# A change to a kernel

A Trainium2 kernel in raw Bass. Each change is traced through the code before it is run; then its result is given, and at the end why.

## The inputs

From the reference program:

~~~python
D_MODEL = 1024
BATCH = 1
SEQ = 1024
DEPTH = 1
DEC_BATCH = 8
DEC_SEQ = 4
PAST_LEN = 1024
PAGE_SIZE = 128
HEAD_DIM = 64
MIX_W = D_MODEL
ATT_W = MIX_W // 2
SB_HEADS = ATT_W // HEAD_DIM
SB_BIAS_INIT = -7.0
CONV_CH = MIX_W - ATT_W
CONV_WIDTH = 31
IN_W = 3 * ATT_W + 2 * CONV_CH
Q_BLOCK = 128
N_EXPERTS = 16
N_EXPERT_GROUPS = 4
EXPERTS_PER_GROUP = N_EXPERTS // N_EXPERT_GROUPS
TOP_K = 2
D_EXPERT = D_MODEL // 2
EPS = 1e-6
kernel_name = 'hymba_stickbreak_conformer_moe_step'
_drawn_inputs = setup_inputs
def setup_inputs(seed: int = 0) -> dict:
    key = jax.random.key(seed)
    ks = jax.random.split(key, 32)
    f32 = jnp.float32
    n_pages = PAST_LEN // PAGE_SIZE
    n_used = DEC_BATCH * n_pages
    n_pool = n_used + n_used // 4
    nrm = lambda k, shape, s: jax.random.normal(k, shape, f32) * s
    page_table = jax.random.permutation(ks[5], n_pool)[:n_used].reshape(DEC_BATCH, n_pages).astype(jnp.int32)
    return {
        'x_prompt': nrm(ks[0], (BATCH, SEQ, D_MODEL), 1.0),
        'x_sample': nrm(ks[1], (DEC_BATCH, DEC_SEQ, D_MODEL), 1.0),
        'cache_k': nrm(ks[2], (DEPTH, n_pool, PAGE_SIZE, SB_HEADS, HEAD_DIM), 1.0),
        'cache_v': nrm(ks[3], (DEPTH, n_pool, PAGE_SIZE, SB_HEADS, HEAD_DIM), 1.0),
        'state_conv': nrm(ks[4], (DEPTH, DEC_BATCH, CONV_WIDTH - 1, CONV_CH), 0.5),
        'page_table': page_table,
        'c_prompt': nrm(ks[6], (BATCH, D_MODEL), 1.0),
        'c_sample': nrm(ks[7], (DEC_BATCH, D_MODEL), 1.0),
        'w_ada': nrm(ks[8], (DEPTH, D_MODEL, 6 * D_MODEL), 0.5 * D_MODEL ** -0.5),
        'b_ada': nrm(ks[9], (DEPTH, 6 * D_MODEL), 0.02),
        'norm_mix': 1.0 + nrm(ks[10], (DEPTH, D_MODEL), 0.05),
        'norm_ffn': 1.0 + nrm(ks[11], (DEPTH, D_MODEL), 0.05),
        'w_in': nrm(ks[12], (DEPTH, D_MODEL, IN_W), D_MODEL ** -0.5),
        'q_norm': 1.0 + nrm(ks[13], (DEPTH, HEAD_DIM), 0.05),
        'k_norm': 1.0 + nrm(ks[14], (DEPTH, HEAD_DIM), 0.05),
        'sb_bias': SB_BIAS_INIT + nrm(ks[25], (DEPTH, SB_HEADS), 0.1),
        'conv_w': nrm(ks[15], (DEPTH, CONV_WIDTH, CONV_CH), CONV_WIDTH ** -0.5),
        'conv_b': nrm(ks[16], (DEPTH, CONV_CH), 0.02),
        'conv_ln_g': 1.0 + nrm(ks[17], (DEPTH, CONV_CH), 0.05),
        'conv_ln_b': nrm(ks[18], (DEPTH, CONV_CH), 0.02),
        'w_out': nrm(ks[19], (DEPTH, MIX_W, D_MODEL), MIX_W ** -0.5),
        'w_router': nrm(ks[20], (D_MODEL, N_EXPERTS), D_MODEL ** -0.5),
        'b_router': nrm(ks[21], (N_EXPERTS,), 0.01),
        'w_gate': nrm(ks[22], (DEPTH, N_EXPERTS, D_MODEL, D_EXPERT), D_MODEL ** -0.5),
        'w_up': nrm(ks[23], (DEPTH, N_EXPERTS, D_MODEL, D_EXPERT), D_MODEL ** -0.5),
        'w_down': nrm(ks[24], (DEPTH, N_EXPERTS, D_EXPERT, D_MODEL), D_EXPERT ** -0.5),
    }
def setup_inputs(seed=0):
    import zlib
    import numpy as np
    out = dict(_drawn_inputs(seed))
    spreads = {}
    factors = {'cache_k': 7.533,
     'cache_v': 5.912,
     'q_norm': 8.0,
     'sb_bias': 6.979,
     'conv_b': 5.156,
     'conv_ln_g': 4.128,
     'conv_ln_b': 8.0}
    for name, (base, spread) in spreads.items():
        noise = np.random.default_rng([zlib.crc32(name.encode()), seed]).standard_normal(out[name].shape)
        drawn = base * np.exp(spread * noise) if base else spread * noise
        out[name] = jnp.asarray(drawn.astype(out[name].dtype))
    for name, factor in factors.items():
        out[name] = (out[name] * factor).astype(out[name].dtype)
    return out
~~~

## The kernel

This version passes the check below. Parts that the changes do not touch are left out, as marked.

~~~python
from contextlib import ExitStack
import concourse.bass as bass
from concourse import mybir
F32 = mybir.dt.float32
BF16 = mybir.dt.bfloat16
I32 = mybir.dt.int32
ALU = mybir.AluOpType
ACT = mybir.ActivationFunctionType
AX_X = mybir.AxisListType.X
P = 128
EPS = 1e-6
NEG = -1.0e30
class Chain:
    def __init__(self, eng, sem):
        self.eng, self.sem, self.n = eng, sem, 0
    def put(self, ins):
        self.n += 1
        ins.then_inc(self.sem, 1)
    def wait(self, back=0):
        if self.n - back > 0:
            self.eng.wait_ge(self.sem, self.n - back)
    def reset(self):
        self.wait()
        self.eng.sem_clear(self.sem)
        self.n = 0
def decoder_step(nc, x_prompt, x_sample, cache_k, cache_v, state_conv, page_table, c_prompt, c_sample,
                 w_ada, b_ada, norm_mix, norm_ffn, w_in, q_norm, k_norm, sb_bias, conv_w, conv_b, conv_ln_g,
                 conv_ln_b, w_out, w_router, b_router, w_gate, w_up, w_down,
                 y_prompt, y_sample, new_k_prompt, new_v_prompt, new_conv_prompt,
                 new_k_sample, new_v_sample, new_conv_sample):
    SEQ, D = x_prompt.shape[1:]
# ... lines 32 to 37 left out
    CW, CC = conv_w.shape[1:]
    TAIL = CW - 1
    E, _, F = w_gate.shape[1:]
    EG = 4
    EPG = E // EG
    KD = D // P
# ... lines 44 to 47 left out
    NCH = CC // P
    NCHUNK = w_in.shape[2] // 512
    NADA = w_ada.shape[2] // D
    UR = P // 2
    MU = (2 * TOK + E * (UR - 1)) // UR
    UNITS_GROUP = (2 * TOK + E // EG * (UR - 1)) // UR
    MP = UNITS_GROUP + UNITS_GROUP % 2
    MT = MP + 4
    MB = MU // 2
    NC = MT + MB
    assert MB <= MP and UR <= NC and TOK // UR + 1 <= NC
    KF = F // P
    assert AW == 512 and CC == 512 and D == 1024 and PAGE == P and NS == 32 and F == 512
# ... lines 61 to 75 left out
    def rows_of(vec, parts, reps=1, width=None, offset=0):
        width = width or vec.shape[-1]
        return bass.AP(vec.tensor, vec.offset + offset, [[0, parts], [0, reps], [1, width]])
    ctx = ExitStack()
    with ctx:
        def sb(name, shape, dt=F32):
            return ctx.enter_context(nc.sbuf_tensor(name, shape, dt))
        def sem(name):
            return ctx.enter_context(nc.semaphore(name))
        big = sb("big", [P, 24576])
        mid = sb("mid", [P, 8192])
        low = sb("low", [P, 9400])
        cvT = sb("cvT", [P, NCH, TOK])
# ... lines 89 to 93 left out
        before = sb("before", [P, P], BF16)
# ... lines 95 to 100 left out
        cw = sb("cw", [P, NCH, 36])
# ... lines 102 to 112 left out
        idx = sb("idx", [P, MT, NIDX], I32)
        w_slot = sb("w_slot", [P, MT])
# ... lines 115 to 120 left out
        pass_exp = sb("pass_exp", [P, 2 * MT], I32)
# ... lines 122 to 137 left out
        NEB = 2
# ... lines 139 to 141 left out
        ex_col = sb("ex_col", [P, NEB], I32)
        eo_col = sb("eo_col", [P, NEB], I32)
        ew_slot = sb("ew_slot", [P, NEB])
# ... lines 145 to 150 left out
        bank = ctx.enter_context(nc.psum_tensor("bank", [P, 8, 512], F32))
# ... lines 152 to 176 left out
        glu_x = low[:, 0:NCH * GX].rearrange("p (c n) -> p c n", c=NCH)
        SX = TAIL + DS
        G0 = NCH * GX
        glu_s = low[:, G0:G0 + NCH * DB * SX].rearrange("p (c b n) -> p c b n", c=NCH, b=DB)
        B0 = G0 + NCH * DB * SX
        NLBUF = 3
        ada_late_sb = low[:, B0:B0 + NLBUF * D].rearrange("p (s n) -> p s n", s=NLBUF)
        modT = low[:, B0 + NLBUF * D:B0 + NLBUF * D + 4 * P].rearrange("p (w c n) -> p w c n", w=2, c=2)
        grow = low[:, B0 + NLBUF * D + 4 * P:B0 + NLBUF * D + 4 * P + AC]
        early_row = low[0:1, B0:B0 + 3 * D]
        ln_a = big[:, 15368:17416].rearrange("p (c n) -> p c n", c=NCH)
        ln_b = big[:, 12288:14336].rearrange("p (c n) -> p c n", c=NCH)
# ... lines 189 to 210 left out
        assert S0 + 1560 + P <= O0
# ... lines 212 to 218 left out
        v_pg = low[:, B0:B0 + NPG * AW].rearrange("p (g n) -> p g n", g=NPG)
# ... lines 220 to 224 left out
        assert 20008 + 2 * P <= O0 and NT * E <= 2 * P
        x1 = low[:, 0:3 * D].rearrange("p (t n) -> p t n", t=3)
        h2 = [low[:, 3 * D:4 * D], low[:, B0 + 3 * D:B0 + 4 * D]]
        mod2 = low[:, B0:B0 + 3 * D].rearrange("p (w n) -> p w n", w=3)
        gffn = h2[1]
        mod2_s = low[:, G0:G0 + 3 * AC].rearrange("p (w n) -> p w n", w=3)
        gffn_s = low[:, G0 + 3 * AC:G0 + 4 * AC]
        assert G0 >= 4 * D and G0 + 4 * AC <= B0 and B0 + 4 * D <= 9400
# ... lines 233 to 249 left out
        r_cmp = small(2 * MT * E)
        r_nt, r_end, r_from = small(E), small(E), small(E)
        r_gu, r_gm, r_half, r_cut, r_shift = small(EG), small(1), small(1), small(1), small(1)
        r_te, r_bu = small(2 * MT), small(MB)
        r_zero, r_ze = small(2, E), small(2)
        r_units = small(1)
        r_au = small(MT)
        r_slot, r_row, r_unit, r_up, r_w = (small(2 * NT) for _ in range(5))
        r_tok, r_far, r_smp, r_t2 = (small(MT) for _ in range(4))
        assert R0[0] <= 8192
# ... lines 260 to 280 left out
        b_unit = early(NBT, NEB)
        b_tok, b_far = early(NEB), early(NEB)
        assert EB0[0] <= 16384
# ... lines 284 to 288 left out
        b_id = early(NBT, 2, NEB, dt=BF16)
        b_at32 = early(NBT, P)
        b_tw = early(NBT, NEB)
# ... lines 292 to 297 left out
        assert EB0[0] <= 17416
        GONE = 32768.0
        at_row = low[:, 4 * D:4 * D + NT * UR].bitcast(BF16).rearrange("p (a n) -> p a n", n=UR)
        T0 = 4 * D + NT * UR
        tile_id = low[:, T0:T0 + NT * 3 * NC].bitcast(BF16).rearrange("p (a w n) -> p a w n", w=3, n=NC)
        T1 = T0 + NT * 3 * NC
        at_row32 = low[:, T1:T1 + 2 * NT * UR].rearrange("p (a n) -> p a n", n=UR)
        tile_w = low[:, T1 + 2 * NT * UR:T1 + 2 * NT * (UR + NC)].rearrange("p (a n) -> p a n", n=NC)
        assert T1 + 2 * NT * (UR + NC) <= 9400
        wts = big[:, :].rearrange("p (s n) -> p s n", s=2)
        wg_sb = wts[:, :, 0:4096].rearrange("p s (k n) -> p s k n", k=KD)
# ... lines 309 to 311 left out
        xe = big[:, 12288:12288 + NEB * D].rearrange("p (s n) -> p s n", s=NEB)
        xeT = big[:, 14336:14336 + NEB * D].rearrange("p (s k n) -> p s k n", s=NEB, k=KD)
        acte = xt[:, :, F:2 * F]
        acteT = cv_flat[:, 0:NEB * F].rearrange("p (s k n) -> p s k n", s=NEB, k=KF)
        ye = cv_flat[:, NEB * F:NEB * F + NEB * D].rearrange("p (s n) -> p s n", s=NEB)
        xg = mid[:, 0:2048].rearrange("p (s n) -> p s n", s=2)
        xgT = mid[:, 2048:4096].rearrange("p (s k n) -> p s k n", s=2, k=KD)
# ... lines 319 to 324 stand in the diff
        names = ("c_in const_in pool_const c_sig c_silu cT_ps cT_sb st_ps st_sb ada_used rows_done late_used "
                 "late_rows mod1_in modT_ps modT_sb qkw_in "
                 "x_sq x_var x_rstd h_ready hT_ps hT_sb mm_chunk sg_done glu_done qk_sq qk_var qk_rstd qk_scaled "
                 "qk_done v_done post_ps glu_sb q_sb k_sb qkT_st conv_st "
# ... lines 329 to 331 left out
                 "tok_ready col_ready exp_ready tiles_ready "
                 "xg_ps xgT_sb xgT_hi g_mm u_mm g_sig g_act act_done aT_ps aT_sb y_mm y_done x1_st "
                 "v_in dve_c pool_c").split()
        S = {n: sem(n) for n in names}
        first = ("x_sq x_var x_rstd h_ready hT_ps hT_sb mm_chunk sg_done glu_done qk_sq qk_var qk_rstd qk_scaled "
                 "qk_done v_done post_ps glu_sb q_sb").split()
        third = ("ln_mean ln_cent ln_sq ln_var ln_dv ln_std ln_norm ln_sig ln_done mod2_in mix_mm x1_tmp x1_done "
                 "x2_sq x2_var x2_rstd h2_done h2_ps").split()
        S |= {n: S[m] for n, m in zip(third, first, strict=True)}
        routing = {"z_ready": ("s_scan", DB), "mask_ready": ("s_a", DB), "rank_ready": ("s_at", DB),
                   "part_ready": ("s_keep", 2 * DB), "hot_ready": ("s_at_sb", 2 * DB),
                   "row32_ready": ("s_o_all", DB), "slots_done": ("s_o_ps", DB)}
# ... lines 344 to 351 left out
        N0 = {n: counted.get(m, NT) for n, m in zip(third, first, strict=True)}
        N0 |= {n: n0 for n, (_, n0) in (routing | merging).items()}
        ada_in = [sem(f"ada_in{i}") for i in range(NEARLY)]
        late_in = [sem(f"late_in{i}") for i in range(NLBUF)]
        brow_in = [sem(f"brow_in{i}") for i in range(2)]
        rows_stored = [sem(f"rows_stored{i}") for i in range(2)]
        x_in = [sem(f"x_in{i}") for i in range(2)]
        kv_st = [sem(f"kv_st{i}") for i in range(2)]
        stage_in = [sem(f"stage_in{i}") for i in range(2)]
# ... lines 361 to 371 left out
        e_w_in, E_W0 = ada_in[0:3], 16 + 16 * DB
        EARLY = 16
        x1_st, X1_ST0 = (S["x1_st"], S["qkw_in"], S["mod1_in"]), (16, 0, 32)
        K0 = 16
# ... lines 376 to 381 stand in the diff
        xb_in = [sem(f"xb_in{i}") for i in range(2)]
        xb_smp_in = [sem(f"xb_smp_in{i}") for i in range(2)]
        smp_st = [sem(f"smp_st{i}") for i in range(2)]
        grow_in = [sem(f"grow_in{i}") for i in range(2)]
        out_st = [sem(f"out_st{i}") for i in range(2)]
# ... lines 387 to 403 left out
        def settle(eng):
            eng.sem_inc(settled, 1)
# ... lines 406 to 416 left out
        assert NTP == 8 and NPG == 8 and DB == 8 and CYCLES == 2 * DB and KS == 2 * PAGE
# ... lines 418 to 423 left out
        assert all([SUB[3 * c + i][0] for i in range(3)] == [2 * c, 2 * c, 2 * c + 1] for c in range(CYCLES))
# ... lines 425 to 441 left out
        def _(sp):
# ... lines 443 to 448 left out
            def load_bias(w):
                sp.dma_start(brow[:, w % 2, :], bass.AP(b_ada.tensor, w * D, [[AC, 4], [0, NS], [1, AC]]))\
# ... lines 451 to 486 left out
            const(taps_in[0:CW, :], conv_w[0])
            const(taps_in[CW:CW + 1, :], conv_b)
            const(taps_in[CW + 1:CW + 2, :], conv_ln_g)
            const(taps_in[CW + 2:CW + 3, :], conv_ln_b)
# ... lines 491 to 494 left out
            const(bb[:, :], bass.AP(sb_bias.tensor, 0, [[0, P], [1, H]]))
            for j in range(4):
                const(bs[NS * j:NS * (j + 1), :], bass.AP(sb_bias.tensor, 0, [[1, H], [0, DS], [1, 1]]))
            const(pt[:, :], page_table.rearrange("b g -> (b g)").rearrange("(a n) -> a n", a=1))
            const(wr[:, :, :], w_router.rearrange("(k p) e -> p k e", p=P))
            const(br[:, :], bass.AP(b_router.tensor, 0, [[0, P], [1, E]]))
            const(qkw[:, 0, :], bass.AP(q_norm.tensor, 0, [[0, P], [1, HD]]))
            const(qkw[:, 1, :], bass.AP(k_norm.tensor, 0, [[0, P], [1, HD]]))
            assert n_const[0] == 16 * N_CONST
# ... lines 504 to 538 left out
            def store_sample():
# ... lines 540 to 544 left out
                for j in range(4):
                    sp.dma_start(bass.AP(new_conv_sample.tensor, (TAIL - DS) * CC + j * P,
# ... lines 547 to 553 left out
            def pages_of(b):
                return [sp.value_load(pt[0:1, bass.ds(b * NPG + g, 1)], min_val=0, max_val=NPOOL - 1) for g in range(NPG)]
            def load_keys(b, pages):
                for g in range(NPG):
                    sp.wait_ge(S["kt_ps"], 8 * b + g + 1)
                    sp.dma_start(k_pg[g], ck[bass.ds(pages[g], 1), :, :].rearrange("a p n -> (a p) n"))\
                        .then_inc(k_in[g], 16)
            def load_values(b, pages):
                sp.wait_ge(S["s_pv"], b + 1)
                for g in range(NPG):
                    sp.dma_start(v_pg[:, g, :], cv[bass.ds(pages[g], 1), :, :].rearrange("a p n -> (a p) n"))\
                        .then_inc(S["v_in"], 16)
                sp.wait_ge(kv_st[0], 32 * 5)
                sp.dma_start(v_new, vs_out[bass.ds(b * DS, DS), :]).then_inc(S["v_in"], 16)
            for t in range(NT):
# ... lines 569 to 574 left out
                loads = [None if m is None or m + NLBUF >= NLATE * KD else m + NLBUF for m in after]
                if loads[0] is not None:
# ... lines 577 to 586 left out
                for m in loads[1:]:
                    if m is not None:
# ... lines 589 to 631 left out
            for w in range(3):
                base = ((2, 4, 3)[w] - 2) * NS * D
                sp.dma_start(mod2[:, w, :], bass.AP(mods_d.tensor, base, [[0, P], [1, D]])).then_inc(S["mod2_in"], 16)
            sp.dma_start(gffn, bass.AP(norm_ffn.tensor, 0, [[0, P], [1, D]])).then_inc(S["mod2_in"], 16)
            sp.wait_ge(S["ln_sum"], N0["ln_sum"] + 2)
            for w in range(3):
                base = ((2, 4, 3)[w] - 2) * NS * D
                for j in range(4):
                    sp.dma_start(mod2_s[NS * j:NS * (j + 1), w, :],
                                 bass.AP(mods_d.tensor, base + D + AC * j, [[D, DB], [0, DS], [1, AC]]))\
                        .then_inc(S["mod2_in"], 16)
            sp.dma_start(gffn_s, bass.AP(norm_ffn.tensor, 0, [[AC, 4], [0, NS], [1, AC]])).then_inc(S["mod2_in"], 16)
            def load_early_expert(ws):
                for w in ws:
                    sp.dma_start((wg_sb, wu_sb, wd_sb)[w][:, 0, :, :],
                                 (w_gate, w_up, w_down)[w][0, bass.ds(chosen, 1), :, :].rearrange("a (k p) n -> p (a k) n", p=P))\
# ... lines 648 to 666 left out
            sp.dma_start(gate_row[:, 0, :], bass.AP(g2_d.tensor, 0, [[0, P], [1, D]])).then_inc(S["e_grow_in"], 16)
            sp.wait_ge(S["tiles_ready"], 1)
            def pass_experts(held, first, n):
                return [[sp.value_load(held[0:1, bass.ds(2 * (first + d) + x, 1)], min_val=0, max_val=E - 1)
                         for x in range(2)] for d in range(n)]
            def load_w(w_sb, w_d, arrived, new, held):
                for x in range(2):
                    src = w_d[0, bass.ds(new[x], 1), :, :].rearrange("a (k p) n -> p (a k) n", p=P)
                    if held[x] is None:
                        sp.dma_start(w_sb[:, x, :, :], src).then_inc(arrived[x], 16)
                    else:
                        sp.dma_start(w_sb[:, x, :, :], src, cond=new[x] != held[x]).then_inc(arrived[x], 16)
            e0, = pass_experts(zero_exp, 0, 1)
            held = sp.value_load(early_exp[0:1, 0:1], min_val=0, max_val=E - 1)
            for landed in e_w_in:
                sp.wait_ge(landed, E_W0 + 16)
            sp.wait_ge(S["e_gu"], N0["e_gu"] + 2 * NEB)
            load_w(wg_sb, w_gate, wg_in, e0, (held, None))
            load_w(wu_sb, w_up, wu_in, e0, (held, None))
            sp.dma_start(wd_sb[:, 1, :, :], w_down[0, bass.ds(e0[1], 1), :, :].rearrange("a (k p) n -> p (a k) n", p=P))\
                .then_inc(wd_in[1], 16)
            sp.wait_ge(S["tiles_ready"], 2)
            e1, e2 = pass_experts(first_exp, 1, 2)
# ... lines 690 to 711 stand in the diff
                    refill(2 * i + 1 + d, *e[d:d + 3])
            for x in range(2):
                for landed, last in ((wg_in, 48), (wu_in, 32), (wd_in, 32)):
                    sp.wait_ge(landed[x], 32 * pairs_used + last)
                    settle(sp)
        @block.gpsimd
        def _(pool):
# ... lines 719 to 731 left out
            for m in (identf, identb):
                ins = pool.affine_select(out=m[:, :], in_=m[:, :], compare_op=ALU.not_equal, fill=1.0, base=0,
                                         pattern=[[-1, P]], channel_multiplier=1)
                if m is identf:
# ... lines 736 to 742 left out
            for v, base, step in ((ramp_i[:, 0:NC], 0, 1), (ramp_i[:, NC:NC + EG], EG, -1),
# ... lines 744 to 748 left out
                                  (ramp_i[:, NC + EG + E + NCAP + 2 * NT + NG:], MT, 1)):
                pool.iota(v, pattern=[[step, v.shape[1]]], base=base, channel_multiplier=0)
# ... lines 751 to 788 left out
            t_smp = cv_tmp.rearrange("p (c b n) -> p c b n", c=NCH, b=DB)
            def per_channel(k):
                return cw[:, :, k:k + 1].unsqueeze(3).broadcast_to([P, NCH, DB, DS])
            c.put(pool.tensor_tensor(y_smp, glu_s[:, :, :, 0:DS], per_channel(0), ALU.mult))
            for tap in range(1, CW):
                c.put(pool.tensor_tensor(t_smp, glu_s[:, :, :, tap:tap + DS], per_channel(tap), ALU.mult))
# ... lines 795 to 797 left out
            c.put(pool.tensor_tensor(y_smp, y_smp, per_channel(CW), ALU.add))
# ... lines 799 to 819 left out
            def rows_at(col):
                return bass.IndirectOffsetOnAxis(ap=col, axis=0)
            for t in range(NT):
                pool.wait_ge(S["x2_var"], N0["x2_var"] + t + 1)
                pool.tensor_tensor(st[:, 2:3], st[:, 0:1], mhalf[:, 0:1], ALU.pow).then_inc(S["x2_rstd"], 1)
                if t == NBT + 1:
# ... lines 826 to 829 left out
                    for s in range(NEB):
# ... lines 831 to 840 left out
            for s in range(NEB):
# ... lines 842 to 847 left out
            def gather_x(t, s, cols):
                pool.tensor_copy(x_col[:, s:s + 1], idx[:, bass.ds(t, 1), 0]).then_inc(S["col_ready"], 1)
# ... lines 850 to 853 left out
            def gather_out(t, s, cols, nth, before=None):
                pool.tensor_copy(o_col[:, s, :], idx[:, bass.ds(t, 1), 1:].rearrange("p a n -> p (a n)"))\
                    .then_inc(S["col_ready"], 1)
                pool.wait_ge(S["col_ready"], cols)
                if before is not None:
# ... lines 859 to 864 left out
                if before is not None:
                    pool.wait_ge(out_st[1 - s], before + EARLY)
                pool.wait_ge(xb_smp_in[s], nth)
# ... lines 868 to 877 left out
            for s in range(NEB):
# ... lines 879 to 882 left out
            for s in range(NEB):
                pool.wait_ge(out_st[s], EARLY)
            gather_out(0, 0, 1, 16)
            pool.wait_ge(S["xg_ps"], 1)
            gather_x(2, 0, 2)
            def step(t, d, nth):
                pool.wait_ge(S["xg_ps"], t + 2)
                settle(pool)
                gather_x(t + 3, 1 - d, 2 * t + 3)
                pool.wait_ge(S["y_done"], t + 2)
                settle(pool)
                scatter_out(d)
                gather_out(t + 1, 1 - d, 2 * t + 4, 16 * nth + 16 * d, 16 * nth)
            pool.wait_ge(S["tiles_ready"], 3)
            pairs_used = pool.value_load(n_pairs[0:1, 0:1], min_val=1, max_val=MP // 2 - 1)
            step(0, 0, 1)
            with pool.Fori(0, MP // 2) as i, pool.If(i < pairs_used):
                step(2 * i + 1, 1, i + 1)
                step(2 * i + 2, 0, i + 2)
# ... lines 902 to 912 left out
        def _(act):
# ... lines 914 to 947 left out
            def evac_taps():
                act.wait_ge(S["st_ps"], 1)
                nc.scalar.activation(cw[:, :, 0:CW + 3],
                                     bank[:, 7, 0:NCH * 64].rearrange("p (k n) -> p k n", k=NCH)[:, :, 0:CW + 3],
# ... lines 952 to 954 left out
            def evac_state(j):
                act.wait_ge(S["st_ps"], j + 2)
                for ch in range(NCH):
                    nc.scalar.activation(
                        glu_s[:, ch, 4 * j:4 * j + 4, 0:TAIL],
                        bank[:, 7, ch * 120:(ch + 1) * 120].rearrange("p (b n) -> p b n", b=4),
                        ACT.Copy).then_inc(S["st_sb"], 1)
            def evac_post(t):
                if t < NTP:
                    act.wait_ge(S["post_ps"], 3 * t + 1)
                    nc.scalar.activation(glu_x[:, :, TAIL + t * P:TAIL + (t + 1) * P],
                                         bank[:, 7, :].rearrange("p (k n) -> p k n", k=NCH), ACT.Copy)\
# ... lines 967 to 978 left out
                else:
                    act.wait_ge(S["post_ps"], 3 * t + 3)
                    nc.scalar.activation(glu_s[:, :, :, TAIL:],
                                         bank[:, 7, 0:P].rearrange("p (c b n) -> p c b n", c=NCH, b=DB),
# ... lines 983 to 1138 left out
            def ln_gate(j):
# ... lines 1140 to 1143 left out
                for ch in range(NCH):
                    nc.scalar.activation(ln_b[:, ch, 0:n], cvT[:, ch, c0:c0 + n], ACT.Sigmoid,
                                         scale=cw[:, ch, CW + 1:CW + 2], bias=cw[:, ch, CW + 2:CW + 3])\
                        .then_inc(S["ln_sig"], 1)
# ... lines 1148 to 1226 left out
            act.wait_ge(S["xg_ps"], 1)
# ... lines 1228 to 1230 left out
            act.wait_ge(S["tiles_ready"], 3)
# ... lines 1232 to 1237 left out
            def step(t, d):
                act.wait_ge(S["xg_ps"], t + 2)
                turned_lo(1 - d)
                turned_act(t, d)
                act.wait_ge(S["g_mm"], t + 2)
                gate_sigmoid(1 - d)
# ... lines 1244 to 1255 left out
        def _(pe):
# ... lines 1257 to 1312 left out
            def turn_post(t):
# ... lines 1314 to 1317 left out
                if t < 2:
                    pe.wait_ge(S["st_sb"], 1 + 2 * NCH * t)
# ... lines 1320 to 1364 left out
            def turn_state(j):
                if j == 0:
                    pe.wait_ge(S["glu_sb"], 1)
                else:
                    pe.wait_ge(S["st_sb"], 1 + NCH)
# ... lines 1370 to 1393 left out
            for t in range(1, NTP):
                s = t % 2
                pe.wait_ge(S["hT_sb"], 2 * t + 2)
                for n, (cc, freed) in enumerate(zip(CHUNKS, ("glu_done", "glu_done", "qk_scaled", "qk_scaled",
# ... lines 1398 to 1418 left out
                    if late_chunk(t, n) is not None:
# ... lines 1420 to 1426 left out
            pe.sem_inc(S["kt_ps"], 8)
            pe.sem_inc(S["s_pv"], 1)
# ... lines 1429 to 1647 left out
            def early_slots():
                pe.wait_ge(S["e_hot"], N0["e_hot"] + 1)
                for t in range(NBT):
                    pe.matmul(bank[:, 7, 128:128 + 2 * NEB].rearrange("p (w n) -> p w n", w=2), b_at[:, t, :], b_id[:, t, :, :],
                              start=(t == 0), stop=(t == NBT - 1))
                pe.wait_ge(S["e_hot32"], N0["e_hot32"] + 1)
                for t in range(NBT):
                    mm = pe.matmul(bank[:, 7, 160:160 + NEB], b_at32[:, t, :], b_tw[:, t, :],
# ... lines 1656 to 1664 left out
            def early_gate_or_up(s, w, k0, k1):
                if w == 0 and k0 == 0:
                    pe.wait_ge(S["e_xsb"], N0["e_xsb"] + 2 * s + 2)
                if w == 1 and s == 1 and k0 == 0:
                    pe.wait_ge(S["h2T_sb"], 2 * NT)
                if k0 == 0:
                    pe.wait_ge(e_w_in[w], E_W0 + 16)
                for k in range(k0, k1):
                    mm = pe.matmul(bank[:, (EG_BANK, EU_BANK)[w][s], :], xeT[:, s, k, :], (wg_sb, wu_sb)[w][:, 0, k, :],
                                   start=(k == 0), stop=(k == KD - 1))
                if k1 == KD:
                    mm.then_inc(S["e_gu"], 1)
            def early_turn_act(s):
                pe.wait_ge(S["e_act"], N0["e_act"] + NEB + s + 1)
# ... lines 1679 to 1725 left out
            early_turn(1)
            router_strips(NTP - 2)
            early_gate_or_up(0, 0, 0, KD // 2)
            row_sum()
# ... lines 1730 to 1744 stand in the diff
            pe.matmul(ranks, identb[:, :], shift_used.rearrange("p t e -> p (t e)"), start=True, stop=False)
            pe.matmul(ranks[:, 0:NBT * E], identb[:, :], shift_gone.rearrange("p t e -> p (t e)"), start=False, stop=False)
            pe.matmul(ranks, before[:, :], r_maskb, start=False, stop=False)
            for t in range(NT):
# ... lines 1749 to 1752 left out
            pe.sem_inc(S["y_mm"], 4)
            def to_slots(out, rows, cols, split):
                for a in range(2 * NT):
                    n = cols(a).shape[-1]
                    for half, c0, c1 in ((slice(0, UR), 0, split), (slice(UR, P), split, n)):
                        mm = pe.matmul(out[half, :, 0:c1 - c0], rows[:, a, :], cols(a)[:, :, c0:c1],
                                       start=(a == 0), stop=(a == 2 * NT - 1))
                mm.then_inc(S["slots_done"], 1)
            early_gate_or_up(1, 1, 0, 6)
            early_turn_act(0)
            early_gate_or_up(1, 1, 6, KD)
# ... lines 1764 to 1770 left out
            early_down(1, 0)
            early_down(1, 1)
            def turn_x(s):
                for k in range(KD):
# ... lines 1775 to 1786 stand in the diff
            def turn_act(s):
                for k in range(KF):
                    mm = pe.transpose(bank[:, 4, k * P:(k + 1) * P], act_t[:, s, k * P:(k + 1) * P], identf[:, :])
                mm.then_inc(S["aT_ps"], 1)
            def down(s, w):
                for k in range(KF):
                    for x in range(2):
                        half = slice(UR * x, UR * (x + 1))
                        mm = pe.matmul(bank[half, 6 + w, :], actT[:, s, k, half], wd_sb[:, x, k, w * 512:(w + 1) * 512],
# ... lines 1796 to 1801 left out
            pe.wait_ge(S["e_asb"], N0["e_asb"] + NEB)
# ... lines 1803 to 1805 left out
            to_slots(bank[:, 3, 0:MT].unsqueeze(1), at_row32, lambda a: tile_w[:, a, :].unsqueeze(1), MT)
            pe.wait_ge(S["hot_ready"], N0["hot_ready"] + 3)
            pe.wait_ge(S["part_ready"], N0["part_ready"] + 1)
            to_slots(bank[:, 2, 0:2 * MT].rearrange("p (w n) -> p w n", w=2), at_row, lambda a: tile_id[:, a, 0:2, :], MT)
            pe.wait_ge(S["xgT_sb"], 1)
            pe.wait_ge(S["xgT_hi"], 1)
            pe.wait_ge(S["e_done"], N0["e_done"] + NEB)
            arrived(wg_in, 16)
# ... lines 1814 to 1820 stand in the diff
                turn_x(1 - d)
                gate_or_up(d, 1, KD // 2, KD)
                pe.wait_ge(S["xgT_sb"], t + 2)
# ... lines 1824 to 1839 stand in the diff
            last = 2 * pairs_used + 1
            arrived(wu_in, 16 * last + 16)
            def last_up(hf, k0, k1):
                f = slice(F // 2 * hf, F // 2 * (hf + 1))
                for k in range(k0, k1):
                    for x in range(2):
                        half = slice(UR * x, UR * (x + 1))
                        mm = pe.matmul(bank[half, LAST_UP[hf], f], xgT[:, 1, k, half], wu_sb[:, x, k, f],
                                       start=(k == 0), stop=(k == KD - 1))
                if k1 == KD:
# ... lines 1850 to 1854 left out
            def last_down(hf, w):
                for k in (2 * hf, 2 * hf + 1):
                    for x in range(2):
                        half = slice(UR * x, UR * (x + 1))
                        mm = pe.matmul(bank[half, 6 + w, :], actT[:, 1, k, half], wd_sb[:, x, k, w * 512:(w + 1) * 512],
# ... lines 1860 to 1878 left out
        def _(dve):
# ... lines 1880 to 1911 left out
            def early_rows(hf):
                half = slice(P * hf, P * hf + P)
                dve.wait_ge(S["ada_used"], 2 * KD * (hf + 1))
                dve.wait_ge(S["grow_sb"], N0["grow_sb"] + 1)
                c.put(V.tensor_copy(mrow[:, 0, half], bank[:, 5 * hf, 0:P]))
                V.scalar_tensor_tensor(mrow[:, 1, half], bank[:, 5 * hf, P:2 * P], 1.0, grow[:, half], ALU.add, ALU.mult)\
# ... lines 1918 to 1925 left out
            def conv_taps(pair, chs, t0, t1):
# ... lines 1927 to 1929 left out
                for tap in range(t0, t1):
                    for ch in chs:
                        out = cvT[:, ch, n0:n0 + 2 * P]
                        src = glu_x[:, ch, n0 + tap:n0 + tap + 2 * P]
                        if tap == 0:
                            c.put(V.tensor_scalar(out, src, cw[:, ch, 0:1], cw[:, ch, CW:CW + 1], ALU.mult, ALU.add))
                        else:
                            c.wait(back=len(chs) - 1)
                            c.put(V.scalar_tensor_tensor(out, src, cw[:, ch, tap:tap + 1], out, ALU.mult, ALU.add))
            LATE_TAP, LATE_FROM = 26, 9
            def conv_part(t, part):
                j = t - 2
                if 0 <= j < NTP - 2:
                    if j == 0 and part == 0:
                        dve.wait_ge(S["st_sb"], 1 + 2 * NCH)
                    chs = (0, 1) if j % 2 == 0 else (2, 3)
                    conv_taps(j // 2, chs, (0, 16, 20, LATE_TAP)[part], (16, 20, LATE_TAP if t == NTP - 1 else CW, CW)[part])
# ... lines 1947 to 2022 left out
            dve.sem_inc(S["qbd_done"], 1)
# ... lines 2024 to 2070 left out
            def conv_tap(tap):
                n0 = SEQ - 2 * P
                for ch in range(NCH):
                    out, x = cvT[:, ch, n0:SEQ], glu_x[:, ch, n0 + tap:SEQ + tap]
                    if tap == 0:
                        c.put(V.tensor_scalar(out, x, cw[:, ch, 0:1], cw[:, ch, CW:CW + 1], ALU.mult, ALU.add))
                    else:
                        c.wait(back=NCH - 1)
                        c.put(V.scalar_tensor_tensor(out, x, cw[:, ch, tap:tap + 1], out, ALU.mult, ALU.add))
            def ln_center(j, in_bank):
# ... lines 2081 to 2083 left out
                V.tensor_tensor(y, y, bank[:, in_bank, 0:n].unsqueeze(1).broadcast_to([P, NCH, n]), ALU.subtract)\
# ... lines 2085 to 2091 left out
            assert TAPS_BY[-1] == CW - 5
            for cy in range(CYCLES):
# ... lines 2094 to 2108 left out
                if LATE_FROM <= cy < LATE_FROM + CW - LATE_TAP:
                    tap = LATE_TAP + cy - LATE_FROM
                    conv_taps(NTP // 2 - 2, (2, 3), tap, tap + 1)
                for tap in range(TAPS_BY[cy], TAPS_BY[cy + 1]):
                    conv_tap(tap)
                if cy == CYCLES - 2:
                    ln_center(0, TURN_BANK["m", 0])
            evac_o_s(DB - 1)
            def ln_swish(j):
# ... lines 2118 to 2125 stand in the diff
                V.tensor_tensor(y, y, ln_b[:, :, 0:n], ALU.mult).then_inc(S["ln_done"], 1)
            def ln_eps(j):
                n, m = LN_BLOCKS[j][0][1], len(LN_BLOCKS[j])
                dve.wait_ge(S["ln_var"], N0["ln_var"] + j + 1)
# ... lines 2130 to 2135 left out
            def ln_scale(j):
# ... lines 2137 to 2139 left out
                V.tensor_tensor(y, y, bank[:, 7, 0:n].unsqueeze(1).broadcast_to([P, NCH, n]), ALU.mult)\
                    .then_inc(S["ln_norm"], 1)
            conv_tap(CW - 5)
            ln_eps(0)
# ... lines 2144 to 2155 stand in the diff
            c.reset()
            c.put(V.tensor_copy(ramp[:, :], ramp_i[:, :]))
            c.put(V.tensor_copy(row_no[:, :], row_no_i[:, :]))
            c.put(V.tensor_scalar(e_parts_i[:, 0, :], row_no_i[:, 0:E], EPG.bit_length() - 1, None, ALU.arith_shift_right))
# ... lines 2160 to 2166 left out
            c.put(V.memset(pass_exp[:, :], E - 1))
# ... lines 2168 to 2267 left out
            def early_places():
                rank = bank[:, 7, 0:NBT * E].rearrange("p (t e) -> p t e", e=E)
                c.put(V.tensor_scalar(b_used, b_top, float(NEB * P), -1.0, ALU.min, ALU.mult))
# ... lines 2271 to 2280 left out
                c.put(V.tensor_scalar(b_taken, b_pos, float(NEB * P), GONE, ALU.is_lt, ALU.mult))
# ... lines 2282 to 2287 left out
                c.put(V.tensor_tensor(b_id[:, :, 1, :], b_unit, col(tile_1[:, 0:NBT], NEB), ALU.mult))
                c.put(V.tensor_tensor(b_tw, b_unit, col(b_we, NEB), ALU.mult))
                c.wait()
                dve.sem_inc(S["e_hot"], 1)
            def early_rows_of_slots():
                dve.wait_ge(S["e_slots"], N0["e_slots"] + 1)
                ids = bank[:, 7, 128:128 + 2 * NEB].rearrange("p (w n) -> p w n", w=2)
                c.put(V.tensor_copy(ew_slot[:, :], bank[:, 7, 160:160 + NEB]))
# ... lines 2296 to 2298 left out
                op(V.tensor_scalar(b_row[:, 0:NEB], b_tok, -float(P), 0.0, ALU.add, ALU.max))
                c.put(V.tensor_copy(ex_col[:, :], b_row[:, 0:NEB]))
# ... lines 2301 to 2303 left out
                dve.sem_inc(S["e_col"], 1)
# ... lines 2305 to 2323 left out
            def early_weigh(s):
                dve.wait_ge(S["e_gu"], N0["e_gu"] + NEB + s + 1)
                dve.wait_ge(S["e_act"], N0["e_act"] + NEB)
                V.scalar_tensor_tensor(acte[:, s, :], bank[:, EU_BANK[s], :], ew_slot[:, s:s + 1], acte[:, s, :],
                                       ALU.mult, ALU.mult).then_inc(S["e_act"], 1)
            def early_combine(s):
                dve.wait_ge(S["e_y"], N0["e_y"] + 2 * s + 2)
                dve.wait_ge(xb_in[s], EARLY)
                dve.wait_ge(S["e_grow_in"], N0["e_grow_in"] + 16)
                for h in range(2):
                    half = slice(512 * h, 512 * (h + 1))
                    c.put(V.tensor_tensor(ye[:, s, half], bank[:, EY_BANK[s] + h, :], gate_row[:, 0, half], ALU.mult))
                c.wait()
                V.tensor_tensor(ye[:, s, :], ye[:, s, :], xb[:, s, :], ALU.add).then_inc(S["e_done"], 1)
            merged(0)
            for t in range(NT):
# ... lines 2340 to 2347 left out
                if t == NBT + 1:
                    early_rows_of_slots()
                    ln_swish(2)
                    expert_order()
                for j, at in LN_AT.items():
# ... lines 2353 to 2361 left out
                    if t == at + 2 and j == 1:
                        ln_swish(j)
# ... lines 2364 to 2407 left out
            for j in range(NEB):
# ... lines 2409 to 2446 left out
            c.put(V.tensor_scalar(r_shift, r_cut, -1.0, float(MT), ALU.mult, ALU.add))
# ... lines 2448 to 2460 left out
            V.tensor_copy(zero_exp[:, :], r_ze).then_inc(S["tiles_ready"], 1)
            c.put(V.tensor_tensor(r_row, r_row, off_row[:, :], ALU.add))
            def experts_of(n, held):
                ends = r_cmp[:, 0:2 * n * E].rearrange("p (x t e) -> p x t e", x=2, e=E)
                for x, unit in ((0, r_au), (1, r_bu)):
                    m = min(n, unit.shape[1])
                    c.wait(back=2)
                    c.put(V.tensor_tensor(ends[:, x, 0:m], row(r_end, m, E),
                                          unit[:, 0:m].unsqueeze(2).broadcast_to([P, m, E]), ALU.is_le))
                c.wait()
                m = min(n, MB)
                exps = r_te[:, 0:2 * n].rearrange("p (x t) -> p x t", x=2)
                held = held[:, :].rearrange("p (t x) -> p t x", x=2)
                for x, m in ((0, n), (1, min(n, MB))):
                    c.put(V.tensor_tensor(ends[:, x, 0:m], ends[:, x, 0:m], row(x_step[:, :], m, E), ALU.mult))
                c.wait()
                for x, m in ((0, n), (1, min(n, MB))):
                    c.put(V.tensor_reduce(exps[:, x, 0:m], ends[:, x, 0:m], AX_X, ALU.add))
                c.wait()
                for x, m in ((0, n), (1, min(n, MB))):
                    c.put(V.tensor_scalar(exps[:, x, 0:m], exps[:, x, 0:m], x_first[:, :], None, ALU.add))
                c.wait()
                for x, m in ((0, n), (1, min(n, MB))):
                    c.put(V.tensor_copy(held[:, 0:m, x], exps[:, x, 0:m]))
                c.wait()
# ... lines 2486 to 2494 left out
            dve.sem_inc(S["hot_ready"], 1)
            V.tensor_tensor(tile_id[:, :, 2, :], *by_token(unit_no, NC), ALU.is_equal).then_inc(S["eq_ready"], 1)
            early_weigh(1)
            dve.wait_ge(S["slots_done"], N0["slots_done"] + 1)
# ... lines 2499 to 2503 left out
            dve.sem_inc(S["tok_ready"], 1)
# ... lines 2505 to 2511 left out
            dve.sem_inc(S["hot_ready"], 1)
# ... lines 2513 to 2516 left out
            c.put(V.tensor_scalar(r_au, unit_no[:, 0:MT], r_half, None, ALU.min))
            c.wait()
            experts_of(NFIRST, first_exp)
            dve.sem_inc(S["tiles_ready"], 1)
            op(V.tensor_tensor(tile_id[:, :, 1, :], tile_id[:, :, 2, :],
                               tile_1.unsqueeze(2).broadcast_to([P, 2 * NT, NC]), ALU.mult))
            dve.sem_inc(S["hot_ready"], 1)
            op(V.tensor_scalar(r_te[:, 0:MP // 2 - 1], unit_no[:, 2:MP].rearrange("p (i s) -> p i s", s=2)[:, :, 0], r_cut,
# ... lines 2525 to 2542 stand in the diff
            for half, n in ((slice(0, UR), MT), (slice(UR, P), MB)):
                c.wait(back=1)
                c.put(V.scalar_tensor_tensor(r_tok[half, 0:n], bank[half, 2, MT:MT + n], float(P), r_tok[half, 0:n],
                                             ALU.mult, ALU.add))
# ... lines 2547 to 2560 left out
            c.put(V.tensor_copy(idx[:, :, 2], r_t2))
            c.wait()
            op(V.tensor_scalar(idx[:, :, 3], idx[:, :, 2], DS.bit_length() - 1, None, ALU.arith_shift_right))
            op(V.tensor_copy(r_t2, idx[:, :, 3]))
# ... lines 2565 to 2570 stand in the diff
            c.reset()
            def gate_swish(s):
                V.tensor_tensor(act_t[:, s, :], act_t[:, s, :], bank[:, 2 * s, :], ALU.mult).then_inc(S["g_act"], 1)
            dve.wait_ge(S["g_sig"], 1)
            gate_swish(0)
            def weigh_act(t, d):
# ... lines 2577 to 2579 left out
                w = w_slot[:, bass.ds(t, 1)]
                V.scalar_tensor_tensor(act_t[:, d, :], bank[:, 2 * d + 1, :], w, act_t[:, d, :], ALU.mult, ALU.mult)\
                    .then_inc(S["act_done"], 1)
            def combine(t, d, nth):
                dve.wait_ge(S["y_mm"], 2 * t + 6)
                dve.wait_ge(xb_in[d], EARLY + 16 * nth)
                dve.wait_ge(grow_in[d], 16 * nth)
                for h in range(2):
                    half = slice(512 * h, 512 * (h + 1))
                    c.put(V.tensor_tensor(y_t[:, d, half], bank[:, 6 + h, :], gate_row[:, d, half], ALU.mult))
                c.wait()
                V.tensor_tensor(y_t[:, d, :], y_t[:, d, :], xb[:, d, :], ALU.add).then_inc(S["y_done"], 1)
            def step(t, d, nth):
                dve.wait_ge(S["xg_ps"], t + 2)
                turned_hi(1 - d)
                weigh_act(t, d)
                dve.wait_ge(S["g_sig"], t + 2)
                gate_swish(1 - d)
                combine(t, d, nth)
            step(0, 0, 1)
            c.reset()
            with dve.Fori(0, MP // 2) as i, dve.If(i < pairs_used):
                step(2 * i + 1, 1, i + 1)
                step(2 * i + 2, 0, i + 2)
# ... lines 2604 to 2606 left out
            for hf in range(2):
                dve.wait_ge(S["u_mm"], last + 1 + hf)
                settle(dve)
                f = slice(F // 2 * hf, F // 2 * (hf + 1))
                V.scalar_tensor_tensor(act_t[:, 1, f], bank[:, LAST_UP[hf], f], w_slot[:, bass.ds(last, 1)], act_t[:, 1, f],
# ... lines 2612 to 2614 left out
            for h in range(2):
                half = slice(512 * h, 512 * (h + 1))
                dve.wait_ge(S["y_mm"], 2 * last + 5 + h)
                c.put(V.tensor_tensor(y_t[:, 1, half], bank[:, 6 + h, :], gate_row[:, 1, half], ALU.mult))
                c.wait()
                V.tensor_tensor(y_t[:, 1, half], y_t[:, 1, half], xb[:, 1, half], ALU.add).then_inc(S["y_done"], 1)
_INS = ['x_prompt', 'x_sample', 'cache_k', 'cache_v', 'state_conv', 'page_table', 'c_prompt', 'c_sample', 'w_ada',
        'b_ada', 'norm_mix', 'norm_ffn', 'w_in', 'q_norm', 'k_norm', 'sb_bias', 'conv_w', 'conv_b', 'conv_ln_g',
        'conv_ln_b', 'w_out', 'w_router', 'b_router', 'w_gate', 'w_up', 'w_down']
# ... lines 2624 to 2646 left out
~~~

## The check

Each version is built for the chip and then run in the instruction-level simulator with its race detector on. The run must end, and the outputs must be finite and agree with the reference within bounds. A version can fail by a data race, a semaphore race, a deadlock, NaN or inf, wrong values, a read of memory that it has not written, or a refusal by the build. The simulator fills memory that was never written with NaN and refuses most reads of bytes that still belong to an earlier tile.

## Change 1, to the kernel above

~~~diff
--- before.py
+++ after.py
@@ -319,6 +319,9 @@
         act_t = xt[:, :, 0:F]
         actT = mid[:, 5120:6144].rearrange("p (s k n) -> p s k n", s=2, k=KF)
         y_t = mid[:, 6144:8192].rearrange("p (s n) -> p s n", s=2)
+        SP0 = 9400 - KD * F
+        wg_next = low[:, SP0:].rearrange("p (k n) -> p k n", k=KD)
+        assert SP0 >= 4 * D
         gate_row = low[:, 0:2 * D].rearrange("p (s n) -> p s n", s=2)
         xb = low[:, 2 * D:4 * D].rearrange("p (s n) -> p s n", s=2)
         settled = sem("settled")
@@ -376,6 +379,7 @@
         w_in_in = [sem(f"w_in_in{i}") for i in range(NCHUNK)] + [S["w_attn_in"], S["w_conv_in"], S["x1_st"]]
         h2_stored = [sem(f"h2_stored{i}") for i in range(2)]
         wg_in = [sem(f"wg_in{i}") for i in range(2)]
+        wg_next_in = sem("wg_next_in")
         wu_in = [sem(f"wu_in{i}") for i in range(2)]
         wd_in = [sem(f"wd_in{i}") for i in range(2)]
         xg_in = [sem(f"xg_in{i}") for i in range(2)]
@@ -690,22 +694,27 @@
             sp.wait_ge(S["e_y"], N0["e_y"] + 2 * NEB)
             sp.dma_start(wd_sb[:, 0, :, :], w_down[0, bass.ds(e0[0], 1), :, :].rearrange("a (k p) n -> p (a k) n", p=P),
                          cond=e0[0] != held).then_inc(wd_in[0], 16)
+            sp.wait_ge(S["slots_done"], N0["slots_done"] + 3)
+            sp.dma_start(wg_next, w_gate[0, bass.ds(e1[1], 1), :, :].rearrange("a (k p) n -> p (a k) n", p=P)).then_inc(wg_next_in, 16)
             sp.wait_ge(S["g_mm"], 1)
+            sp.sem_inc(wg_in[1], 16)
             settle(sp)
-            load_w(wg_sb, w_gate, wg_in, e1, e0)
+            sp.dma_start(wg_sb[:, 0, :, :], w_gate[0, bass.ds(e1[0], 1), :, :].rearrange("a (k p) n -> p (a k) n", p=P),
+                         cond=e1[0] != e0[0]).then_inc(wg_in[0], 16)
             sp.wait_ge(S["tiles_ready"], 3)
             pairs_used = sp.value_load(n_pairs[0:1, 0:1], min_val=1, max_val=MP // 2 - 1)
-            def refill(t, now, nxt, then):
+            def refill(t, now, nxt, then, gates=None):
                 sp.wait_ge(S["u_mm"], t + 1)
                 settle(sp)
                 load_w(wu_sb, w_up, wu_in, nxt, now)
                 sp.wait_ge(S["g_mm"], t + 2)
                 settle(sp)
-                load_w(wg_sb, w_gate, wg_in, then, nxt)
+                load_w(wg_sb, w_gate, wg_in, then, gates or nxt)
                 sp.wait_ge(S["y_mm"], 2 * t + 6)
                 settle(sp)
                 load_w(wd_sb, w_down, wd_in, nxt, now)
-            refill(0, e0, e1, e2)
+            refill(0, e0, e1, e2, (e1[0], e0[1]))
+            sp.wait_ge(S["tiles_ready"], 4)
             with sp.Fori(0, MP // 2) as i, sp.If(i < pairs_used):
                 e = pass_experts(pass_exp, 2 * i + 1, 4)
                 for d in range(2):
@@ -1730,15 +1739,15 @@
             route(NTP - 1)
             router_sum(NTP - 2)
             early_gate_or_up(0, 0, KD // 2, KD)
-            early_gate_or_up(1, 0, 0, 3)
+            early_gate_or_up(1, 0, 0, 1)
             route(NTP)
             router_strips(NTP - 1)
-            early_gate_or_up(1, 0, 3, 4)
+            early_gate_or_up(1, 0, 1, 4)
             router_sum(NTP - 1)
             router_strips(NTP)
-            early_gate_or_up(1, 0, 4, 5)
+            early_gate_or_up(1, 0, 4, 7)
             router_sum(NTP)
-            early_gate_or_up(1, 0, 5, KD)
+            early_gate_or_up(1, 0, 7, KD)
             early_gate_or_up(0, 1, 0, KD)
             pe.wait_ge(S["mask_ready"], N0["mask_ready"] + 2)
             ranks = bank[:, 0, 0:(NT + 1) * E]
@@ -1775,12 +1784,13 @@
                     mm = pe.transpose(bank[:, 4 + k // 4, (k % 4) * P:(k % 4 + 1) * P],
                                       xg[:, s, k * P:(k + 1) * P], identf[:, :])
                 mm.then_inc(S["xg_ps"], 1)
-            def gate_or_up(s, w, k0, k1):
+            def gate_or_up(s, w, k0, k1, held=None):
                 w_sb = (wg_sb, wu_sb)[w]
+                held = held or (w_sb[:, 0, :, :], w_sb[:, 1, :, :])
                 for k in range(k0, k1):
                     for x in range(2):
                         half = slice(UR * x, UR * (x + 1))
-                        mm = pe.matmul(bank[half, 2 * s + w, :], xgT[:, s, k, half], w_sb[:, x, k, :],
+                        mm = pe.matmul(bank[half, 2 * s + w, :], xgT[:, s, k, half], held[x][:, k, :],
                                        start=(k == 0), stop=(k == KD - 1))
                 if k1 == KD:
                     mm.then_inc(S[("g_mm", "u_mm")[w]], 1)
@@ -1814,7 +1824,7 @@
             gate_or_up(0, 0, 0, KD)
             pe.wait_ge(S["tiles_ready"], 3)
             pairs_used = pe.value_load(n_pairs[0:1, 0:1], min_val=1, max_val=MP // 2 - 1)
-            def step(t, d, nth):
+            def step(t, d, nth, gates=None):
                 arrived(wu_in, 16 * t + 16)
                 gate_or_up(d, 1, 0, KD // 2)
                 pe.wait_ge(xg_in[1 - d], EARLY + 16 * nth + 16 * d)
@@ -1824,16 +1834,18 @@
                 pe.wait_ge(S["xgT_hi"], t + 2)
                 pe.wait_ge(S["act_done"], t + 1)
                 arrived(wg_in, 16 * t + 32)
-                gate_or_up(1 - d, 0, 0, KD // 2)
+                if gates is not None:
+                    pe.wait_ge(wg_next_in, 16)
+                gate_or_up(1 - d, 0, 0, KD // 2, gates)
                 pe.wait_ge(S["act_done"], t + 2)
                 turn_act(d)
-                gate_or_up(1 - d, 0, KD // 2, KD)
+                gate_or_up(1 - d, 0, KD // 2, KD, gates)
                 pe.wait_ge(S["aT_sb"], t + 1)
                 pe.wait_ge(S["y_done"], t + 1)
                 arrived(wd_in, 16 * t + 16)
                 down(d, 0)
                 down(d, 1)
-            step(0, 0, 1)
+            step(0, 0, 1, (wg_sb[:, 0, :, :], wg_next))
             with pe.Fori(0, MP // 2) as i, pe.If(i < pairs_used):
                 step(2 * i + 1, 1, i + 1)
                 step(2 * i + 2, 0, i + 2)
@@ -2118,8 +2130,8 @@
                 c0, n = LN_COLS[j]
                 y = cvT[:, :, c0:c0 + n]
                 dve.wait_ge(S["ln_norm"], N0["ln_norm"] + j + 1)
-                dve.wait_ge(S["ln_sig"], N0["ln_sig"] + NCH * (j + 1))
                 for ch in range(NCH):
+                    dve.wait_ge(S["ln_sig"], N0["ln_sig"] + NCH * j + ch + 1)
                     c.put(V.tensor_scalar(cvT[:, ch, c0:c0 + n], cvT[:, ch, c0:c0 + n], cw[:, ch, CW + 1:CW + 2],
                                           cw[:, ch, CW + 2:CW + 3], ALU.mult, ALU.add))
                 c.wait()
@@ -2144,12 +2156,11 @@
             ln_diag(0)
             conv_tap(CW - 4)
             ln_scale(0)
+            ln_swish(0)
             dve.wait_ge(S["mod2_in"], N0["mod2_in"] + 16 * 17)
             for m2, g in ((mod2, gffn), (mod2_s, gffn_s)):
                 c.put(V.scalar_tensor_tensor(m2[:, 1, :], m2[:, 1, :], 1.0, g, ALU.add, ALU.mult))
-            conv_tap(CW - 3)
-            ln_swish(0)
-            for tap in range(CW - 2, CW):
+            for tap in range(CW - 3, CW):
                 conv_tap(tap)
             c.wait()
             dve.sem_inc(S["conv_done"], 1)
@@ -2525,18 +2536,17 @@
                                None, ALU.is_lt))
             op(V.tensor_reduce(r_half, r_te[:, 0:MP // 2 - 1], AX_X, ALU.add))
             op(V.tensor_copy(n_pairs[:, :], r_half))
-            experts_of(MT, pass_exp)
             dve.sem_inc(S["tiles_ready"], 1)
-            for j in range(NEB):
-                early_combine(j)
             def turned_hi(s):
                 V.tensor_copy(xgT[:, s, 4:8, :], bank[:, 5, :].rearrange("p (k n) -> p k n", k=4))\
                     .then_inc(S["xgT_hi"], 1)
+            for j in range(NEB):
+                early_combine(j)
+            dve.wait_ge(S["xg_ps"], 1)
+            turned_hi(0)
             dve.wait_ge(S["slots_done"], N0["slots_done"] + 2)
             c.put(V.tensor_copy(w_slot[0:UR, :], bank[0:UR, 3, 0:MT]))
             c.put(V.tensor_copy(w_slot[UR:, 0:MB], bank[UR:, 3, 0:MB]))
-            dve.wait_ge(S["xg_ps"], 1)
-            turned_hi(0)
             dve.wait_ge(S["slots_done"], N0["slots_done"] + 3)
             for half, n in ((slice(0, UR), MT), (slice(UR, P), MB)):
                 c.put(V.tensor_copy(r_tok[half, 0:n], bank[half, 2, 0:n]))
@@ -2565,6 +2575,8 @@
             op(V.scalar_tensor_tensor(r_t2, r_t2, 1.0, r_smp, ALU.add, ALU.mult))
             op(V.tensor_copy(idx[:, :, 3], r_t2))
             dve.sem_inc(S["tok_ready"], 1)
+            experts_of(MT, pass_exp)
+            dve.sem_inc(S["tiles_ready"], 1)
             pairs_used = dve.value_load(n_pairs[0:1, 0:1], min_val=1, max_val=MP // 2 - 1)
             dve.sem_inc(S["act_done"], 1)
             dve.sem_inc(S["y_done"], 1)
~~~

### Trace

1. Hunks in order.
 - `wg_next` takes the last KD*F columns of `low`.
 - A semaphore `wg_next_in` is added.
 - SP waits `slots_done`, loads e1[1]'s gate weights into `wg_next`, raises `wg_in[1]` by hand and loads only slot 0. `refill` gains `gates`, and a `tiles_ready` 4 wait precedes the loop.
 - PE re-splits `early_gate_or_up(1, 0, ...)`.
 - `gate_or_up` gains `held`; PE `step` gains `gates` and a wait.
 - `ln_swish` waits `ln_sig` per channel.
 - `ln_swish(0)` moves before the `mod2_in` wait.
 - `turned_hi(0)` moves before the `w_slot` copies.
 - `experts_of(MT, pass_exp)` moves after `tok_ready`, with a fourth `tiles_ready`.

2. Space of `wg_next`. KD = 8 and F = 512, so it is 4096 columns and SP0 = 5304. With the 30-row tail GX should be 1054, so G0 = 4216; 4 * 8 * 34 = 1088 gives B0 = 5304. This agrees with the assert `B0 + 4 * D <= 9400`. The live neighbours `gate_row` and `xb` end at 4096. SBUF does not grow.

3. Earlier tenants of 5304:9400. MP: (2112 + 252) // 64 = 36; MT = 40, MB = 48 // 2 = 24, NC = 64. `at_row` ends at 4096 + 576 = 4672, `tile_id` at 6400, `at_row32` at 7552, `tile_w` at 8704. Could the DMA overwrite these while PE reads them? PE's last two `to_slots` calls read `at_row32`/`tile_w` and then `at_row`/`tile_id`. DVE waits for +1 before them, so they raise the count to +2 and +3. MATMULs complete in program order, so SP's wait for +3 covers the reads. PE had also waited `hot_ready` +3 and `part_ready` +1, which place the writers earlier. The columns 8704:9400 belonged to `h2[1]` (8376:9400), whose first part `tile_w` had already replaced; the same order covers it. Closed.

4. Values in the gate slots. e0 fills `wg_sb` 0 and 1. After `g_mm` 1, slot 0 gets e1[0] with `cond=e1[0] != e0[0]`; slot 1 keeps e0[1]. PE `step(0, 0, 1, (wg_sb[:, 0, :, :], wg_next))` multiplies x = 0 by slot 0 and x = 1 by `wg_next`, which holds e1[1]. `refill(0, e0, e1, e2, (e1[0], e0[1]))` then compares e2 with what the slots really hold. Loop trip i = 0 calls `refill(1, ...)` without `gates`, and both slots then hold e2. A tuple is truthy, so `held or` picks correctly. `held[x][:, k, :]` is a [128, 512] fp32 SBUF operand, as before.

5. Counts. Could the manual `sem_inc(wg_in[1], 16)` meet the wrong wait? At `g_mm` 1 PE has passed `arrived(wg_in, 16)`, so no DMA is in flight on that semaphore. It goes 16 to 32, and t = 0 waits 32. The next DMA on it follows `g_mm` 2, issued after that wait, and gives 48. The loop's later counts and the final `32 * pairs_used + 48` are unchanged. `wg_next_in` has one DMA and one wait of 16, the full increment by which the Trainium skill's DMA page says all data has landed. Nothing ambiguous remains.

6. Does SP stall a cycle? PE reaches `slots_done` +3 before `gate_or_up(0, 0, ...)`, so SP's new wait is weaker than the `g_mm` 1 wait behind it. `refill(0)` needs `u_mm` 1, `g_mm` 2 and `y_mm` 6, none of which needs `tiles_ready` 4. DVE issues the fourth increment before its own step 0. No cycle.

7. `pass_exp` is read by SP only inside the loop, now after `tiles_ready` 4. The other printed waiters ask for 1 to 3; 1 and 2 still mean the same DVE points. n_pairs is written before 3.

8. Inputs of the moved `experts_of`: `r_au`, `r_bu`, `r_end`, `x_step` and `x_first`, with `r_te` and `r_cmp` as scratch. The printed lines between do not write the inputs; `r_te`'s use for `n_pairs` is already finished by `op`. The r-tensors are `small` slices, bounded by 8192 and probably in `mid`, whose base is left out. Could `xgT` or `y_t` overwrite them? `y_t` is written by DVE later. `actT` follows `turn_act(0)`, behind `act_done`, which DVE raises after `experts_of`. `xgT[1]` (3072:4096) can be filled after `xg_ps` 2, possibly while `experts_of` runs. The r-tensors used for `idx` already ran in that window, but `r_cmp` sits below them, so its base decides; the printed lines do not show an overlap.

9. PSUM after the earlier `turned_hi(0)`. PE may now begin step 0 sooner: gate 0 in bank 0, up 0 in bank 1, `turn_x(1)` in banks 4 and 5. DVE still reads banks 2 and 3. Gate 1 writes bank 2 only after `act_done` 1, raised after `idx`; up 1 in bank 3 is later. Banks 4 and 5 are rewritten only behind `xgT_sb` 1 and `xgT_hi` 1. `e_done` covers the early banks.

10. DVE now waits `xg_ps` 1 before `slots_done` +2. The position of `turn_x(0)` is left out, but PE waits `xgT_sb` 1 after both `to_slots` calls, and those printed calls need nothing DVE produces after this point. Either order advances.

11. `ln_swish`. ACT raises `ln_sig` once per channel in order, and the Trainium skill states ScalarE is strict FIFO. DVE overwrites `cvT[:, ch]` only after that channel's sigmoid has read it; other channels are disjoint. The product waits for all four. `ln_swish(0)` depends on `ln_norm` from the preceding `ln_scale(0)`, not on `mod2`. Its `c.wait()` completes earlier taps, so `conv_tap(CW - 3)` with `wait(back=3)` has its operands; taps CW-3 to CW-1 still run before `conv_done`.

12. The early splits cover k as 0-1, 1-4, 4-7, 7-8: all eight, start and stop once, same bank. One more semaphore is taken; the total cannot be formed from the printed lines.

13. Weighing: the riskiest new access is the DMA into `wg_next` over the routing tables, closed by `sp.wait_ge(S["slots_done"], N0["slots_done"] + 3)`. The residual doubts are the base of `r_cmp` and the semaphore total. The forecast is a pass.

Verdict before the run: it passes the check (chance of passing: 77 in 100).

### Result

The version passed the check. It also gave the right result on a Trainium2 chip.

## Why change 1 passed

A near version failed with a semaphore race:

~~~text
SemaphoreRace: SP (I-803) increments semaphore 216:wg_in1 from 16 to 32 and is not ordered after PE (I-7007)'s wait for it >= 16, which can be met by SP (I-755) (incremented it to 16) and also by this update: on hardware the wait may pass after either.
~~~

From that version to this one:

~~~diff
--- before.py
+++ after.py
@@ -380,4 +380,5 @@
         h2_stored = [sem(f"h2_stored{i}") for i in range(2)]
         wg_in = [sem(f"wg_in{i}") for i in range(2)]
+        wg_next_in = sem("wg_next_in")
         wu_in = [sem(f"wu_in{i}") for i in range(2)]
         wd_in = [sem(f"wd_in{i}") for i in range(2)]
@@ -695,6 +696,7 @@
                          cond=e0[0] != held).then_inc(wd_in[0], 16)
             sp.wait_ge(S["slots_done"], N0["slots_done"] + 3)
-            sp.dma_start(wg_next, w_gate[0, bass.ds(e1[1], 1), :, :].rearrange("a (k p) n -> p (a k) n", p=P)).then_inc(wg_in[1], 16)
+            sp.dma_start(wg_next, w_gate[0, bass.ds(e1[1], 1), :, :].rearrange("a (k p) n -> p (a k) n", p=P)).then_inc(wg_next_in, 16)
             sp.wait_ge(S["g_mm"], 1)
+            sp.sem_inc(wg_in[1], 16)
             settle(sp)
             sp.dma_start(wg_sb[:, 0, :, :], w_gate[0, bass.ds(e1[0], 1), :, :].rearrange("a (k p) n -> p (a k) n", p=P),
@@ -1833,4 +1835,6 @@
                 pe.wait_ge(S["act_done"], t + 1)
                 arrived(wg_in, 16 * t + 32)
+                if gates is not None:
+                    pe.wait_ge(wg_next_in, 16)
                 gate_or_up(1 - d, 0, 0, KD // 2, gates)
                 pe.wait_ge(S["act_done"], t + 2)
~~~

The likeliest break is `wg_in[1]`. PE's `arrived(wg_in, 16)` must mean that the e0[1] gate weights landed, yet the count must reach 32 for step 0 although slot 1 gets no second load there. The version puts the data signal on its own semaphore, `.then_inc(wg_next_in, 16)`. It raises the count by `sp.sem_inc(wg_in[1], 16)` only after `sp.wait_ge(S["g_mm"], 1)`. The first `g_mm` increment sits on the last matmul of `gate_or_up(0, 0, 0, KD)`, which PE issues after its wait, so the rise from 16 to 32 cannot meet that wait. PE separately waits `wg_next_in` 16 before it multiplies by `wg_next`.

The near version put `.then_inc(wg_in[1], 16)` on the early DMA, ordered only by `slots_done`, which PE reaches before its wait. The message says this: SP I-803's rise from 16 to 32 is not ordered after PE I-7007's wait for 16, which I-755 can also meet. The rule comes from the message. The DMA page of the Trainium skill adds the harm: two DMAs in flight on one semaphore can fill a count before the first has landed. The near version on a chip: not run.

The trace in hindsight. The forecast was right. Step 5 decided it: the manual increment follows `g_mm` 1, so no DMA is in flight on `wg_in[1]` and its 16-to-32 rise is ordered; counts 32, 48 and `32 * pairs_used + 48` recount correctly. One clause of step 6 is too strong: `g_mm` 2 and `y_mm` 6 sit behind `act_done` 1, which DVE raises after the fourth `tiles_ready`. They wait for nothing that SP's own `tiles_ready` 4 wait holds back, so its conclusion of no cycle stands. Step 8 left the base of `r_cmp` open, and step 12 the semaphore total; the passing build and run settle both for this version. Step 2's G0 = 4216 rested on an unprinted GX, step 9's early banks on unprinted bank numbers, and step 10 on the unprinted place of `turn_x(0)`.

To carry over. When a prefetch into a spare buffer is issued earlier than the load it replaces, check that its increment cannot meet an older wait on the same semaphore: it needs its own semaphore, or an order after that wait, as `g_mm` gives here, or an order after the increments that the wait counted.
